# A change to a kernel

A Trainium2 kernel in raw Bass. Each change is traced through the code before it is run; then its result is given, and at the end why.

## The inputs

From the reference program:

~~~python
D_MODEL = 1024
BATCH = 1
SEQ = 512
DEPTH = 1
DEC_BATCH = 8
DEC_SEQ = 4
PAST_LEN = 2048
PAGE_SIZE = 128
EPS = 1e-6
N_MEM = 256
POOL_WINDOWS = (2, 4, 8, 16)
POOL_GROUP = 128
POOL_WIDTH = POOL_GROUP * len(POOL_WINDOWS)
POOL_HIST = max(POOL_WINDOWS) - 1
MLA_HEADS = 8
Q_LORA = 384
KV_LORA = 256
QK_NOPE = 64
QK_ROPE = 32
V_HEAD = 64
ROPE_BASE = 10000.0
ATTN_BLOCK = 128
X_HEADS = 4
X_HEAD_DIM = 128
X_WIDTH = X_HEADS * X_HEAD_DIM
N_BRANCH = 3
SPLITS = (POOL_WIDTH, Q_LORA, KV_LORA, QK_ROPE, X_WIDTH)
IN_WIDTH = sum(SPLITS) + N_BRANCH * D_MODEL
PEER_HEADS = 8
N_KEYS = 128
N_EXPERTS = N_KEYS * N_KEYS
PEER_QDIM = 256
PEER_HALF = PEER_QDIM // 2
PEER_TOPK = 16
PEER_CHUNK = 128
kernel_name = 'pool_mla_memory_peer_hybrid_step'
~~~

The reference program's inputs, by name, type and shape:

~~~text
x_prompt: float32 [1, 512, 1024]
x_sample: float32 [8, 4, 1024]
cache_kv_latent: float32 [1, 160, 128, 256]
cache_k_rope: float32 [1, 160, 128, 32]
state_pool: float32 [1, 8, 15, 512]
cache_mem_k: float32 [1, 8, 256, 4, 128]
cache_mem_v: float32 [1, 8, 256, 4, 128]
page_table: int32 [8, 16]
mem_prompt: float32 [1, 256, 1024]
attn_norm: float32 [1, 1024]
w_in: float32 [1, 1024, 4768]
q_norm: float32 [1, 384]
kv_norm: float32 [1, 256]
w_q_up: float32 [1, 384, 8, 96]
w_uk: float32 [1, 256, 8, 64]
w_uv: float32 [1, 256, 8, 64]
w_pool_grp: float32 [1, 4, 128, 128]
pool_scale: float32 [1, 512]
mem_norm: float32 [1, 1024]
w_mem_k: float32 [1, 1024, 4, 128]
w_mem_v: float32 [1, 1024, 4, 128]
w_pool_out: float32 [1, 512, 1024]
w_mla_out: float32 [1, 512, 1024]
w_x_out: float32 [1, 512, 1024]
w_o: float32 [1, 1024, 1024]
ffn_norm: float32 [1, 1024]
w_peer_q: float32 [1, 1024, 8, 256]
peer_k1: float32 [1, 128, 128]
peer_k2: float32 [1, 128, 128]
peer_u: float32 [1, 16384, 1024]
peer_v: float32 [1, 16384, 1024]
final_norm: float32 [1024]
~~~

## The kernel

This version passes the check below. Parts that the changes do not touch are left out, as marked.

~~~python
from contextlib import ExitStack
import concourse.bass as bass
from concourse import mybir
from concourse.bass import DynSlice, IndirectOffsetOnAxis
ALU = mybir.AluOpType
ACT = mybir.ActivationFunctionType
F32 = mybir.dt.float32
U32 = mybir.dt.uint32
AX_X = mybir.AxisListType.X
P = 128
D = 1024
DK = D // P
EPS = 1e-6
NS = 32
NB = 8
TS = 4
SEQ = 512
NT = NS + SEQ
HALF = NT // 2
TILES = 1 + SEQ // P
# ... lines 21 to 23 left out
H = 8
NOPE, ROPE, VD = 64, 32, 64
# ... lines 26 to 29 left out
PGRP = 4
LATW = KL + ROPE
OFF_U, OFF_CQ, OFF_CKV, OFF_KR, OFF_QX, OFF_G = 0, 512, 896, 1152, 1184, 1696
EH, NKEY, TOPK = 8, 128, 16
# ... lines 34 to 40 stand in the diff
MEM_SCALE = float(XD) ** -0.5
def rows(t):
    return NS if t == 0 else P
def cols(t):
    return slice(0, NS) if t == 0 else slice(NS + (t - 1) * P, NS + t * P)
def slot(t):
    return (t - 1) % TILES
# ... lines 48 to 77 left out
def hybrid_step(nc, x_prompt, x_sample, cache_lat, cache_kr, state_pool, cache_mk, cache_mv, page_table,
# ... lines 79 to 82 left out
    with ExitStack() as ctx:
        sem = lambda name: ctx.enter_context(nc.semaphore(name))
        ARENA = 207 * 1024
        arena = ctx.enter_context(nc.sbuf_tensor("arena", [P, ARENA // 4], F32))
        bank = ctx.enter_context(nc.psum_tensor("bank", [P, 8, 512], F32))
        def at(kb, shape, dt=F32):
            n = 1
            for s in shape:
                n *= s
            a = int(kb * 256)
            assert a == kb * 256 and a + n <= ARENA // 4, (kb, shape)
            v = arena[:, a:a + n]
            if dt != F32:
                v = v.bitcast(dt)
            if len(shape) > 1:
                names = "abcd"[:len(shape)]
                v = v.rearrange(f"p ({' '.join(names)}) -> p {' '.join(names)}",
                                **{n: s for n, s in zip(names, shape)})
            return v
# ... lines 102 to 113 left out
        std = at(4.0625, [16])
        rstd = at(4.125, [16])
        pagetab = at(4.25, [P], mybir.dt.int32)
        gkv = at(4.75, [KL])
        gfin = at(6, [D])
        gffn = at(10, [D])
# ... lines 120 to 177 left out
        prbT = at(176, [2, 4, P])
        otm = at(180, [2, 512])
        wmg = at(62.5, [2, 3, 12, P])
        mgT = at(98.5, [DK, NT])
# ... lines 182 to 225 stand in the diff
        sqrt_done, xs_done, xT_mm, xT_ev = map(sem, ("sqrt_done", "xs_done", "xT_mm", "xT_ev"))
        ld_ring = [sem(f"ld_ring{i}") for i in range(WRING)]
        st_mm, st_ev = sem("st_mm"), sem("st_ev")
        rstd_read, q_sqrt, q_norm_done, kr_done, c_mm, c_ev_d, c_ev_a = map(
            sem, ("rstd_read", "q_sqrt", "q_norm_done", "kr_done", "c_mm", "c_ev_d", "c_ev_a"))
        qu_mm, qu_ev, qu_rope, qt_mm, qt_ev = map(sem, ("qu_mm", "qu_ev", "qu_rope", "qt_mm", "qt_ev"))
        hi_mm, hi_ev, uo_mm, uo_ev, pool_d, pool_mm, pool_ev = map(
            sem, ("hi_mm", "hi_ev", "uo_mm", "uo_ev", "pool_d", "pool_mm", "pool_ev"))
        ld_pool = sem("ld_pool")
        uk_mm, uk_ev, ql_mm, ql_ev = map(sem, ("uk_mm", "uk_ev", "ql_mm", "ql_ev"))
        ld_page = [sem(f"ld_page{i}") for i in range(8)]
        pt_mm, pt_ev, pt_ed, ps_mm, ps_ev, ps_max, ps_exp, pp_mm, pp_ev, pv_free, pv_mm, pv_ev, po_mm, po_ev = map(
            sem, ("pt_mm", "pt_ev", "pt_ed", "ps_mm", "ps_ev", "ps_max", "ps_exp", "pp_mm", "pp_ev", "pv_free",
                  "pv_mm", "pv_ev", "po_mm", "po_ev"))
        so_mm, so_ev, sot_mm, sot_ev = map(sem, ("so_mm", "so_ev", "sot_mm", "sot_ev"))
        ld_sm0 = 16 * PGRP * NB // 2
        (mt_mm, mt_ev, ms_mm, ms_max, ms_exp, mp_mm, mp_ev, mo_mm, mo_ev, mx_mm, mx_ev) = map(
            sem, ("mt_mm", "mt_ev", "ms_mm", "ms_max", "ms_exp", "mp_mm", "mp_ev", "mo_mm", "mo_ev",
                  "mx_mm", "mx_ev"))
        kv_mm, kv_ev, krk_done = sem("kv_mm"), sem("kv_ev"), sem("krk_done")
        (at_mm, at_max, at_exp, at_tm, at_te, at_pv, at_oe, at_xm, at_xe) = map(
            sem, ("at_mm", "at_max", "at_exp", "at_tm", "at_te", "at_pv", "at_oe", "at_xm", "at_xe"))
        ld_mg = [sem(f"ld_mg{i}") for i in range(2)]
        mg_mm, mg_sig, mg_ev = sem("mg_mm"), sem("mg_sig"), sem("mg_ev")
# ... lines 250 to 256 stand in the diff
        v_in = [sem(f"v_in{i}") for i in range(RING)]
        (tk_gap, tk_exp, id_next, id_a, id_b, g_b, gelu_done, w_done, diag_done, u_free, v_free,
         acc_free, h_a, h_b) = map(sem, (
            "tk_gap", "tk_exp", "id_next", "id_a", "id_b", "g_b", "gelu_done", "w_done", "diag_done",
            "u_free", "v_free", "acc_free", "h_a", "h_b"))
        f_sqrt, f_out = sem("f_sqrt"), sem("f_out")
        st_y = [sem("st_y0"), sem("st_y1")]
        stored, st_lat, st_pool = sem("stored"), sem("st_lat"), sem("st_pool")
        dve_chain, act_chain = sem("dve_chain"), sem("act_chain")
        carrier = sem("carrier")
        block = ctx.enter_context(nc.Block())
        @block.sync
        def _(sp):
            n_store = 0
            def store(dst, src):
                nonlocal n_store
                n_store += 1
                sp.dma_start(dst, src).then_inc(stored, 16)
            def load_x(i):
                if i >= 3:
                    sp.wait_ge(xT_mm, 2 * (i - 2))
                dst = xin[:, i % 3]
                if i == 0:
                    sp.dma_start(dst[0:NS], x_sample.rearrange("b t d -> (b t) d")).then_inc(ld_x[0], 16)
                elif i < TILES:
                    sp.dma_start(dst, x_prompt[0, (i - 1) * P:i * P]).then_inc(ld_x[i % 3], 16)
# ... lines 283 to 285 left out
            def load_stream(j):
# ... lines 287 to 290 left out
                if what in ("qkv", "u", "qx"):
                    c += {"qkv": OFF_CQ, "u": OFF_U, "qx": OFF_QX}[what]
                    src = w_in[0][:, c:c + w]
                else:
                    src = (w_mem_k if what == "mk" else w_mem_v)[0].rearrange("d h e -> d (h e)")[:, c:c + w]
                sp.dma_start(wring[:, j % WRING, :, 0:w], src.rearrange("(k p) n -> p k n", p=P)).then_inc(
# ... lines 297 to 308 left out
            sp.dma_start(causal[:], c_causal).then_inc(ld_gain, 16)
            sp.dma_start(smask[0:NS], c_smask).then_inc(ld_gain, 16)
            sp.dma_start(trig[:], c_trig).then_inc(ld_gain, 16)
            sp.dma_start(cntfix[:], c_cnt).then_inc(ld_gain, 16)
            sp.dma_start(iota16[:], c_iota).then_inc(ld_gain, 16)
            sp.dma_start(gq[:], q_norm[0].rearrange("(k p) -> p k", p=P), allow_slow_non_contiguous=True).then_inc(ld_gain, 16)
# ... lines 315 to 321 stand in the diff
            sp.dma_start(wqup[:], w_q_up[0].rearrange("(k p) h e -> p k (h e)", p=P)).then_inc(ld_w, 16)
            sp.dma_start(wuk[:], w_uk[0].rearrange("(k p) h e -> p k (h e)", p=P)).then_inc(ld_w, 16)
            sp.dma_start(wuv[:], w_uv[0].rearrange("(k p) h e -> p k (h e)", p=P)).then_inc(ld_w, 16)
# ... lines 325 to 327 left out
            for k, dst in enumerate((mk_p, mv_p)):
                store(dst[0, 0].rearrange("(m p) h e -> p m (h e)", p=P), mkv[:, k])
            sp.wait_ge(q_norm_done, 10)
            sp.wait_ge(kr_done, 1)
            for dst, src in ((lat_s[0].rearrange("b t c -> (b t) c"), cqkv[0:NS, 0, QL:QL + KL]),
# ... lines 333 to 335 left out
                sp.dma_start(dst, src).then_inc(st_lat, 16)
# ... lines 337 to 344 left out
            def load_group(b, g):
                s = (b % 2) * 4 + g
                if b >= 2:
                    sp.wait_ge(pv_free, 4 * (b - 2) + g + 1)
                for k in range(PGRP):
                    n = b * PAGES + g * PGRP + k
# ... lines 351 to 357 stand in the diff
            sp.wait_ge(pv_mm, NB)
            for b in range(NB):
                if b >= 3:
                    sp.wait_ge(mo_mm, b - 2)
                    sp.wait_ge(mt_mm, 2 * (b - 2))
                for k, src in enumerate((cache_mk, cache_mv)):
                    sp.dma_start(smem[:, b % 3, k], src[0, b].rearrange("(m p) h e -> p m (h e)", p=P)).then_inc(
# ... lines 365 to 381 left out
            sp.dma_start(wo[:], w_o[0].rearrange("(k p) n -> p k n", p=P)).then_inc(ld_wo, 16)
            sp.dma_start(hall[0:NS, slot(0)], x_sample.rearrange("b t d -> (b t) d")).then_inc(ld_wo, 16)
            sp.dma_start(hall[:, 0:TILES - 1], x_prompt[0].rearrange("(t p) d -> p t d", p=P)).then_inc(ld_wo, 16)
            for f in range(2, DK):
                load_merge(f)
            sp.wait_ge(mg_mm, 3 * DK)
# ... lines 388 to 397 stand in the diff
                dst = y_s.rearrange("b t d -> (b t) d") if t == 0 else y_p[0, (t - 1) * P:t * P]
                sp.dma_start(dst, outb[0:rows(t), n % 2]).then_inc(st_y[n % 2], 16)
            sp.wait_ge(st_y[0], 48)
# ... lines 401 to 405 left out
        def _(pool):
            pool.memset(ss[:], 1.0).then_inc(zeroed, 1)
            pool.memset(cqkv[:, 0], 0.0).then_inc(zeroed, 1)
            pool.memset(krp[:], 0.0).then_inc(zeroed, 1)
            pool.memset(uP[:, :, 0:HIST], 0.0).then_inc(zeroed, 1)
            pool.memset(eps[:], EPS).then_inc(zeroed, 1)
# ... lines 412 to 418 stand in the diff
                for g in range(4):
                    s = (b % 2) * 4 + g
                    if b >= 2:
                        pool.wait_ge(pv_free, 4 * (b - 2) + g + 1)
                    for k in range(PGRP):
                        n = b * PAGES + g * PGRP + k
                        page = pool.value_load(pagetab[0:1, n:n + 1], min_val=0, max_val=cache_kr.shape[1] - 1)
                        pool.dma_start(pages[:, s, k, KL:LATW],
                                       cache_kr[0][DynSlice(page, 1)].rearrange("a p c -> (a p) c")).then_inc(
                            u_in[s], 16)
            def gather(ring, land, k, table, ix):
                pool.sem_inc(carrier, 1)
                pool.indirect_dma_start(out=ring[:, k % RING], out_offset=None, in_=table[0],
                                        in_offset=IndirectOffsetOnAxis(ap=ix, axis=0)).then_inc(land[k % RING], 16)
            pool.wait_ge(id_next, 1)
            for k in range(16):
                pool.wait_ge(u_free, k + 1)
                gather(uring, u_in, k, peer_u, idN[:, k:k + 1])
            def half_1(it):
                pool.wait_ge(id_a, it + 1)
                for k in range(16):
                    pool.wait_ge(u_free, it * 32 + (16 + k + 1))
                    gather(uring, u_in, k, peer_u, idA[:, 16 + k:17 + k])
                    pool.wait_ge(v_free, it * 32 + (k + 1 + VCRED))
                    gather(vring, v_in, k, peer_v, idA[:, k:k + 1])
            def half_2(it, last):
                pool.wait_ge(id_b, it + 1)
                if not last:
                    pool.wait_ge(id_next, it + 2)
                for k in range(16):
                    if not last:
                        pool.wait_ge(u_free, it * 32 + (32 + k + 1))
# ... lines 451 to 466 stand in the diff
            half_2(ITS - 1, True)
        @block.tensor
        def _(pe):
            def turn(dst, src, n):
                return pe.transpose(dst, src, eye[0:n, 0:n])
            def sum_k(dst, lhs, rhs, n):
                for k in range(n):
                    last = pe.matmul(dst, lhs(k), rhs(k), start=(k == 0), stop=(k == n - 1))
                return last
# ... lines 476 to 573 left out
            for n in range(2 * PG):
                g, half = n // 2, n % 2
# ... lines 576 to 606 left out
            def page_scores(b, g):
# ... lines 608 to 614 left out
                dst = bank[0:NS, 3 + m % 2, 0:w]
# ... lines 616 to 754 left out
            def att_scores(u):
# ... lines 756 to 758 left out
                dst = bank[:, u % 3, 0:L]
# ... lines 760 to 763 left out
            def att_turn(u):
                L = ATT[u][3]
# ... lines 766 to 804 left out
            for n in range(3 * DK):
# ... lines 806 to 810 left out
                src = (pyT, moT, xoT)[i]
                for half in range(2):
                    span = slice(half * HALF, (half + 1) * HALF)
                    sum_k(bank[:, 4 * (n % 2) + half, 0:HALF], lambda k: wmg[:, f % 2, i, k],
                          lambda k: xnT[:, k, span], DK)
                for half in range(2):
                    span = slice(half * HALF, (half + 1) * HALF)
                    last = sum_k(bank[:, 4 * (n % 2) + 2 + half, 0:HALF], lambda k: wmg[:, f % 2, i, 8 + k],
                                 lambda k: src[:, k, span], 4)
# ... lines 820 to 880 stand in the diff
        def _(act):
            chain = 0
            def link(ins):
                nonlocal chain
                chain += 1
                ins.then_inc(act_chain, 1)
                act.wait_ge(act_chain, chain)
            def copy(dst, src, scale=1.0):
                return act.activation(dst, src, ACT.Copy, scale=scale)
            def root_mean(r, col, src, width):
                link(act.activation(junk[0:r, 0:width], src, ACT.Square, accum_out=ss[0:r, col:col + 1]))
                return act.activation(std[0:r, col:col + 1], ss[0:r, col:col + 1], ACT.Sqrt, scale=1.0 / width,
                                      bias=eps[0:r])
            act.wait_ge(zeroed, 5)
            def squares(i):
                act.wait_ge(ld_x[i % 3], 16 * (i // 3 + 1))
                r = NS if i == 0 else P
                root_mean(r, i, xin[0:r, i % 3], D).then_inc(sqrt_done, 1)
# ... lines 899 to 972 left out
            for c in range(2):
                src = bank[:, 4].rearrange("p (h c b t) -> p c b h t", h=H, c=2, b=NB)[:, c]
# ... lines 975 to 1031 left out
            for n in range(14):
                act.wait_ge(kv_mm, n + 1)
                if n < 2:
                    dst, r = mkT[:, 2 * n:2 * n + 2].rearrange("p a b -> p (a b)"), P
                elif n < 10:
                    dst, r = kT[0:NOPE, n - 2], NOPE
                else:
                    dst, r = vtm[:, n - 10], P
                copy(dst, bank[0:r, n % 8]).then_inc(kv_ev, 1)
            for u in range(len(ATT) + 5):
# ... lines 1042 to 1049 left out
                if 1 <= u <= len(ATT):
                    L = ATT[u - 1][3]
# ... lines 1052 to 1054 left out
                    copy(prbT[:, (u - 1) % 2, 0:L // P].rearrange("p a b -> p (a b)"),
                         bank[:, 3 + (u - 1) % 2, 0:L]).then_inc(at_te, 1)
                for g, (kind, q, _, end) in enumerate(GROUPS):
                    if u - 4 == end + 1:
                        act.wait_ge(at_xm, g + 1)
                        dst = moT if kind == "mla" else xoT
                        copy(dst[:, :, cols(q + 1)], bank[:, 7].rearrange("p (c n) -> p c n", c=4)).then_inc(at_xe, 1)
            for n in range(3 * DK):
                act.wait_ge(mg_mm, n + 1)
                if n >= 2:
# ... lines 1065 to 1097 stand in the diff
                act.activation(gexp[:], top[:], ACT.Exp).then_inc(tk_exp, 1)
            def diagonals(it, b, last_step=False):
                act.wait_ge(w_done, it * 2 + (b + 1))
                for k in range(16):
                    act.wait_ge(v_free, it * 32 + (16 * b + k + 1))
                    act.sem_inc(carrier, 1)
                    act.activation(diag[:, k], ident[:, 1 if last_step else 0], ACT.Copy,
# ... lines 1105 to 1137 stand in the diff
            diagonals(last, 0, True)
            act.wait_ge(u_free, last * 32 + (RING + 32))
            act.activation(act_g[:], act_a[:], ACT.Gelu).then_inc(gelu_done, 1)
            diagonals(last, 1, True)
            for n in range(TILES):
                t = (n + 1) % TILES
                act.wait_ge(acc_free, 2 * ITS + (2 if t == 0 else 0))
                if n >= 1:
                    act.wait_ge(f_out, n)
                root_mean(rows(t), 0, hall[0:rows(t), slot(t)], D).then_inc(f_sqrt, 1)
        @block.vector
        def _(dve):
            chain = 0
            def link(ins):
                nonlocal chain
                chain += 1
                ins.then_inc(dve_chain, 1)
                dve.wait_ge(dve_chain, chain)
            tt, ts, stt = dve.tensor_tensor, dve.tensor_scalar, dve.scalar_tensor_tensor
            dve.wait_ge(zeroed, 5)
            dve.wait_ge(ld_const, 48)
            def scale_x(i):
# ... lines 1160 to 1162 left out
                ts(xin[0:r, i % 3], xin[0:r, i % 3], rstd[0:r, i:i + 1], None, ALU.mult).then_inc(xs_done, 1)
            def out_x(i):
                r = NS if i == 0 else P
                for c in range(2):
                    n = 2 * i + c
                    dve.wait_ge(xT_mm, n + 1)
                    src = bank[:, n % 4].rearrange("p (k r) -> p k r", k=4)[:, :, 0:r]
                    g = (gattn if i < TILES else gmem)[:, 4 * c:4 * c + 4].unsqueeze(2).to_broadcast([P, 4, r])
                    dst = xnT[:, 4 * c:4 * c + 4, cols(i)] if i < TILES else \
                        mnT[:, 4 * c:4 * c + 4, (i - TILES) * P:(i - TILES + 1) * P]
                    tt(dst, src, g, ALU.mult).then_inc(xT_ev, 1)
            for i in range(8):
                if i < 7:
# ... lines 1176 to 1182 stand in the diff
                dve.reciprocal(rstd[0:r, 0:1], std[0:r, 0:1]).then_inc(rstd_read, 1)
                dve.wait_ge(rstd_read, 2 * t + 1)
                ts(cqkv[0:r, t, 0:QL], cqkv[0:r, t, 0:QL], rstd[0:r, 0:1], None, ALU.mult).then_inc(q_norm_done, 1)
                dve.wait_ge(q_sqrt, 2 * t + 2)
                dve.reciprocal(rstd[0:r, 1:2], std[0:r, 0:1]).then_inc(rstd_read, 1)
                dve.wait_ge(rstd_read, 2 * t + 2)
                stt(cqkv[0:r, t, QL:QL + KL], cqkv[0:r, t, QL:QL + KL], rstd[0:r, 1:2], gkv[0:r], ALU.mult,
                    ALU.mult).then_inc(q_norm_done, 1)
            def rope(dst, src, cos, sin, ta, tb):
                half = ROPE // 2
                x1, x2 = src[..., 0:half], src[..., half:ROPE]
# ... lines 1194 to 1201 left out
            for t in range(TILES):
                r = rows(t)
                dve.wait_ge(c_mm, 2 * t + 1)
                src = bank[:, 2 * (t % 2), 0:3 * P].rearrange("p (k r) -> p k r", k=3)[:, :, 0:r]
                tt(qnT[:, :, cols(t)], src, gq.unsqueeze(2).to_broadcast([P, 3, r]), ALU.mult).then_inc(c_ev_d, 1)
# ... lines 1207 to 1304 left out
            for u in range(len(ATT) + 3):
                if u < len(ATT):
# ... lines 1307 to 1312 left out
                    ts(nmax[:, u:u + 1], nmax0[:, u:u + 1], -(MLA_SCALE if kind == "mla" else MEM_SCALE), None,
                       ALU.mult).then_inc(at_max, 1)
                for g, (kind, q, first, end) in enumerate(GROUPS):
                    if u - 3 == end:
# ... lines 1317 to 1322 left out
                        tt(otm[:, g % 2].rearrange("p (h e) -> p h e", h=n),
                           bank[:, 5 + g % 2].rearrange("p (h e) -> p h e", h=n),
                           rinv[:, first:end + 1].unsqueeze(2).to_broadcast([P, n, 512 // n]), ALU.mult).then_inc(at_oe, 1)
            for n in range(3 * DK):
# ... lines 1327 to 1329 left out
                out = mgT[:, f].rearrange("p (a b) -> p a b", a=2)
                if i == 0:
                    if f == 0:
                        dve.wait_ge(st_lat, 16 * 4)
                    tt(out, sig[:, n % 2], bank[:, b:b + 2, 0:HALF], ALU.mult).then_inc(mg_ev, 1)
                    dve.wait_ge(mg_ev, n + 1)
                else:
                    link(tt(mtmp[:], sig[:, n % 2], bank[:, b:b + 2, 0:HALF], ALU.mult))
                    tt(out, out, mtmp[:], ALU.add).then_inc(mg_ev, 1)
                    dve.wait_ge(mg_ev, n + 1)
# ... lines 1340 to 1363 stand in the diff
                step(dve.max(values[:, 0:8], source))
                step(dve.max_index(indices[:, 0:8], values[:, 0:8], source))
                step(dve.match_replace(source, values[:, 0:8], source, NEG))
                step(dve.max(values[:, 8:16], source))
                step(dve.max_index(indices[:, 8:16], values[:, 8:16], source))
            def pick_sides(at_step):
                step(dve.tensor_copy(sc.rearrange("p a b -> p (a b)"),
                                     scores[:, DynSlice(at_step, 1)].rearrange("p x a b -> p (x a b)")))
                for q in range(4):
                    top16(val[:, q], vix[:, q], sc[:, q])
                step(dve.tensor_copy(vixf[:], vix[:]))
            def pick_pairs(n):
# ... lines 1376 to 1380 left out
                tt(top[:], top0[:], top0[:, :, 0:1].to_broadcast([P, 2, 16]), ALU.subtract).then_inc(tk_gap, 1)
# ... lines 1382 to 1385 left out
                for side, pos, dst in ((0, selaf, e1), (1, selbf, e2)):
                    step(tt(onehot[:], pos.rearrange("p a b -> p (a b)").unsqueeze(2).to_broadcast([P, 32, 16]),
                            iota16.unsqueeze(1).to_broadcast([P, 32, 16]), ALU.is_equal))
                    for h in range(2):
                        part = onehot[:, 16 * h:16 * h + 16]
# ... lines 1391 to 1393 left out
                stt(idN[:].rearrange("p (a b) -> p a b", a=2), e1[:], float(NKEY), e2[:], ALU.mult, ALU.add).then_inc(id_next, 1)
# ... lines 1395 to 1399 left out
            def products(land0, h, ready, n, k0=0, k1=16):
                if k0 == 0:
                    dve.wait_ge(ready, n)
                for k in range(k0, k1):
                    dve.wait_ge(u_in[k % RING], land0 + U0 + 16 * (k // RING + 1))
                    dve.tensor_tensor_reduce(uring[:, k % RING], uring[:, k % RING], h[:], 1.0, 0.0, ALU.mult, ALU.add,
                                             act_a[:, k:k + 1]).then_inc(u_free, 1)
            def weights(n, diags, gates):
# ... lines 1408 to 1410 left out
                tt(wts[:], act_g[:], gates, ALU.mult).then_inc(w_done, 1)
            def add_sum(it, b):
                dve.wait_ge(v_free, it * 32 + 16 * (b + 2))
                dve.wait_ge(acc_free, it * 2 + (b + 2))
                if isinstance(it, int):
                    y = hall[:, it % 4 if it < ITS - 1 else slot(0)]
                else:
                    y = hall[:, DynSlice(it % 4, 1)].rearrange("p a d -> p (a d)")
                tt(y, y, bank[:, 2 * b:2 * b + 2].rearrange("p a b -> p (a b)"), ALU.add).then_inc(acc_free, 1)
# ... lines 1420 to 1439 stand in the diff
                add_sum(it, 0)
                dve.wait_ge(w_done, it * 2 + 2)
                hand_over(0)
                products(it * 64 + 64, hA, h_a, it + 2)
                weights(it * 2 + 3, it * 32 + 32, gN[:, 0:16])
# ... lines 1445 to 1451 stand in the diff
            products(last * 64 + 32, hB, h_b, last + 1)
            dve.wait_ge(g_b, last + 1)
            weights(last * 2 + 2, last * 32 + 16, gB[:])
            def final(n):
                t = (n + 1) % TILES
                r = rows(t)
                dve.wait_ge(f_sqrt, n + 1)
                link(dve.reciprocal(rstd[0:r, 8 + n % 2:9 + n % 2], std[0:r, 0:1]))
                if n >= 2:
# ... lines 1461 to 1466 stand in the diff
            add_sum(last, 1)
            final(TILES - 1)
_INS = ["x_prompt", "x_sample", "cache_kv_latent", "cache_k_rope", "state_pool", "cache_mem_k", "cache_mem_v",
        "page_table", "mem_prompt", "attn_norm", "w_in", "q_norm", "kv_norm", "w_q_up", "w_uk", "w_uv",
        "w_pool_grp", "pool_scale", "mem_norm", "w_mem_k", "w_mem_v", "w_pool_out", "w_mla_out", "w_x_out",
        "w_o", "ffn_norm", "w_peer_q", "peer_k1", "peer_k2", "peer_u", "peer_v", "final_norm"]
_OUTS = [(1, SEQ, D), (NB, TS, D), (1, 1, SEQ, KL), (1, 1, SEQ, ROPE), (1, 1, HIST, 512),
# ... lines 1474 to 1516 left out
~~~

## The check

Each version is built for the chip and then run in the instruction-level simulator with its race detector on. The run must end, and the outputs must be finite and agree with the reference within bounds. A version can fail by a data race, a semaphore race, a deadlock, NaN or inf, wrong values, a read of memory that it has not written, or a refusal by the build. The simulator fills memory that was never written with NaN and refuses most reads of bytes that still belong to an earlier tile. The race detector takes semaphore waits and drains, with what follows from them, as order. Queue order serves between TensorE's matmuls and transposes, except in the row-tile case below; on another engine it does not order a compute instruction's write after an earlier compute instruction's read, whatever the distance. It also counts as data races, when nothing orders them, two engines on one PSUM bank and 32-partition quadrant, reads included; two matmuls from different row tiles of one tiling mode into one bank and quadrant; and two Pool instructions in which different Q7 cores both read or both write the same 16 partitions, the cores being counted from each operand's start partition. A wait on an engine's compute instruction covers its earlier compute instructions. Most reads of SBUF or PSUM bytes last written under another tensor's name are refused, padding included.

## Change 1, to the kernel above

~~~diff
--- before.py
+++ after.py
@@ -34,7 +34,9 @@
 ITS = 17
 RING = 8
 VCRED = 16 - RING
-PICK_AT, GELU_AT = 9, 14
+Q_LOADS = [0, 1, 2, 3] + list(range(16))
+EARLY = 4
+Q_STEPS = 6
 PICK_ROW = 10
 NEG = -3.0e38
 MLA_SCALE = float(QD) ** -0.5
@@ -182,44 +184,44 @@
         sig = at(115.5, [2, 2, HALF])
         mtmp = at(119.75, [2, HALF])
         wo = at(122, [DK, D])
-        hall = at(154, [TILES, D])
-        hn = at(174, [TILES, D])
+        hall = at(167, [TILES, D])
+        hn = at(187, [TILES, D])
         hnT = at(20, [DK, NT])
-        wpq = at(37, [4, DK, P])
-        qp = at(53, [2, NT])
-        keysT = at(57.5, [2, P])
-        keys = at(58.5, [2, P])
-        scores = at(60, [ITS, 4, NKEY])
-        uring = at(98.5, [RING, D])
-        vring = at(20, [RING, D])
-        hA, hB = at(131, [D]), at(135, [D])
-        diag = at(139, [16, P])
-        sc = at(147, [4, NKEY])
-        cand = at(149, [2, 256])
-        onehot = at(151, [32, 16])
-        val = at(153, [4, 16])
-        vix = at(153.25, [4, 16], U32)
-        vixf = at(153.5, [4, 16])
-        top, top0 = at(153.75, [2, 16]), at(153.875, [2, 16])
-        sel = at(195, [2, 16], U32)
-        sela = at(195.125, [2, 16], U32)
-        selb = at(195.25, [2, 16], U32)
-        selaf = at(195.375, [2, 16])
-        selbf = at(195.5, [2, 16])
-        e1 = at(195.625, [2, 16])
-        e2 = at(195.75, [2, 16])
-        gexp = at(195.875, [2, 16])
-        gs2 = at(196, [8])
-        gr2 = at(196.125, [8])
-        idN = at(196.25, [32], U32)
-        idA = at(196.375, [32], U32)
-        idB = at(196.5, [16], U32)
-        gN = at(196.625, [32])
-        gB = at(196.75, [16])
-        act_a = at(196.875, [16])
-        act_g = at(197, [16])
-        wts = at(197.125, [16])
-        outb = at(98.5, [2, D])
+        wpq = at(37, [2, DK, P])
+        qp = at(45, [2, NT])
+        keysT = at(49.25, [2, P])
+        keys = at(50.25, [2, P])
+        scores = at(93, [ITS, 4, NKEY])
+        uring = at(61, [RING, D])
+        vring = at(127, [RING, D])
+        hA, hB = at(6, [D]), at(14, [D])
+        diag = at(159, [16, P])
+        sc = at(54.5, [4, NKEY])
+        cand = at(56.5, [2, 256])
+        onehot = at(58.5, [32, 16])
+        val = at(51.25, [4, 16])
+        vix = at(51.5, [4, 16], U32)
+        vixf = at(51.75, [4, 16])
+        top, top0 = at(52.0, [2, 16]), at(52.125, [2, 16])
+        sel = at(52.25, [2, 16], U32)
+        sela = at(52.375, [2, 16], U32)
+        selb = at(52.5, [2, 16], U32)
+        selaf = at(52.625, [2, 16])
+        selbf = at(52.75, [2, 16])
+        e1 = at(52.875, [2, 16])
+        e2 = at(53.0, [2, 16])
+        gexp = at(53.125, [2, 16])
+        gs2 = at(53.25, [8])
+        gr2 = at(53.375, [8])
+        idN = at(53.5, [32], U32)
+        idA = at(53.625, [32], U32)
+        idB = at(53.75, [16], U32)
+        gN = at(53.875, [32])
+        gB = at(54.0, [16])
+        act_a = at(54.125, [16])
+        act_g = at(54.25, [16])
+        wts = at(54.375, [16])
+        outb = at(61, [2, D])
         ld_const, ld_gain, ld_w, ld_state = sem("ld_const"), sem("ld_gain"), sem("ld_w"), sem("ld_state")
         zeroed = sem("zeroed")
         ld_x = [sem(f"ld_x{i}") for i in range(3)]
@@ -250,7 +252,7 @@
         ld_wo, wo_mm, wo_ev = sem("ld_wo"), sem("wo_mm"), sem("wo_ev")
         hn_rep, h_sqrt, h_norm, hT_mm, hT_ev = map(sem, ("hn_rep", "h_sqrt", "h_norm", "hT_mm", "hT_ev"))
         ld_keys, key_mm, key_ev = sem("ld_keys"), sem("key_mm"), sem("key_ev")
-        ld_pq = [sem(f"ld_pq{i}") for i in range(4)]
+        ld_pq = [sem(f"ld_pq{i}") for i in range(2)]
         pq_mm, pq_ev, sc_mm, sc_ev = map(sem, ("pq_mm", "pq_ev", "sc_mm", "sc_ev"))
         u_in = [sem(f"u_in{i}") for i in range(RING)]
         U0 = 16 * PGRP * NB // 2
@@ -315,7 +317,6 @@
             sp.dma_start(pscale[:], pool_scale[0].rearrange("(k p) -> p k", p=P), allow_slow_non_contiguous=True).then_inc(ld_gain, 16)
             sp.dma_start(gkv[:], kv_norm.to_broadcast([P, KL])).then_inc(ld_gain, 16)
             sp.dma_start(gffn[:], ffn_norm.to_broadcast([P, D])).then_inc(ld_gain, 16)
-            sp.dma_start(gfin[:], final_norm.rearrange("(a d) -> a d", a=1).to_broadcast([P, D])).then_inc(ld_gain, 16)
             sp.dma_start(pagetab[0:1], page_table.rearrange("(a b) n -> a (b n)", a=1)).then_inc(ld_gain, 16)
             sp.dma_start(hist[0:NB * HIST], state_pool[0].rearrange("b t c -> (b t) c")).then_inc(ld_state, 16)
             store(pool_s[0][:, 0:HIST - TS], state_pool[0][:, TS:HIST])
@@ -351,7 +352,7 @@
                     page = sp.value_load(pagetab[0:1, n:n + 1], min_val=0, max_val=cache_lat.shape[1] - 1)
                     sp.dma_start(pages[:, s, k, 0:KL],
                                  cache_lat[0][DynSlice(page, 1)].rearrange("a p c -> (a p) c")).then_inc(ld_page[s], 16)
-            sp.wait_ge(ld_gain, 16 * 11)
+            sp.wait_ge(ld_gain, 16 * 10)
             for b in range(NB):
                 for g in range(4):
                     load_group(b, g)
@@ -388,10 +389,12 @@
             sp.dma_start(keys[:, 0], peer_k1[0]).then_inc(ld_keys, 16)
             sp.dma_start(keys[:, 1], peer_k2[0]).then_inc(ld_keys, 16)
             wq = w_peer_q[0].rearrange("(k p) h (a c) -> p k (h a) c", p=P, a=2)
-            for j in range(16):
-                if j >= 4:
-                    sp.wait_ge(pq_mm, j - 3)
-                sp.dma_start(wpq[:, j % 4], wq[:, :, j]).then_inc(ld_pq[j % 4], 16)
+            for i, j in enumerate(Q_LOADS):
+                if i >= 2:
+                    sp.wait_ge(pq_mm, i - 1)
+                sp.dma_start(wpq[:, i % 2], wq[:, :, j]).then_inc(ld_pq[i % 2], 16)
+            sp.wait_ge(w_done, 2 * ITS - 1)
+            sp.dma_start(gfin[:], final_norm.rearrange("(a d) -> a d", a=1).to_broadcast([P, D])).then_inc(ld_gain, 16)
             for n in range(TILES):
                 t = (n + 1) % TILES
                 sp.wait_ge(f_out, n + 1)
@@ -412,7 +415,7 @@
             pool.memset(spare[:, 0:1], 0.0).then_inc(u_free, RING)
             pool.memset(spare[:, 1:2], 0.0).then_inc(v_free, 16)
             pool.memset(spare[:, 2:3], 0.0).then_inc(acc_free, 2)
-            pool.wait_ge(ld_gain, 16 * 11)
+            pool.wait_ge(ld_gain, 16 * 10)
             pool.wait_ge(pool_d, PG)
             pool.wait_ge(qt_mm, 2 * TILES)
             for b in range(NB):
@@ -451,16 +454,7 @@
                         gather(uring, u_in, k, peer_u, idN[:, k:k + 1])
                     pool.wait_ge(v_free, it * 32 + (16 + k + 1 + VCRED))
                     gather(vring, v_in, k, peer_v, idB[:, k:k + 1])
-            pool.wait_ge(id_a, 1)
-            for k in range(16):
-                pool.wait_ge(u_free, 16 + k + 1)
-                gather(uring, u_in, k, peer_u, idA[:, 16 + k:17 + k])
-            pool.wait_ge(pq_mm, 16)
-            for k in range(16):
-                pool.wait_ge(v_free, k + 1 + VCRED)
-                gather(vring, v_in, k, peer_v, idA[:, k:k + 1])
-            half_2(0, False)
-            with nc.gpsimd.Fori(1, ITS - 1) as it:
+            with nc.gpsimd.Fori(0, ITS - 1) as it:
                 half_1(it)
                 half_2(it, False)
             half_1(ITS - 1)
@@ -820,61 +814,87 @@
                 last.then_inc(mg_mm, 1)
             pe.wait_ge(mg_ev, 3 * DK)
             pe.wait_ge(ld_wo, 48)
-            for t in range(TILES + 1):
-                if t < TILES:
-                    for c in range(2):
-                        n = 2 * t + c
-                        if n >= 4:
-                            pe.wait_ge(wo_ev, n - 3)
-                        sum_k(bank[0:rows(t), n % 4], lambda k: mgT[:, k, cols(t)],
-                              lambda k: wo[:, k, c * 512:(c + 1) * 512], DK).then_inc(wo_mm, 1)
-                if t >= 1:
-                    r = rows(t - 1)
-                    pe.wait_ge(h_norm, t)
-                    for c in range(2):
-                        n = 2 * (t - 1) + c
-                        if n >= 4:
-                            pe.wait_ge(hT_ev, n - 3)
-                        for k in range(4):
-                            last = turn(bank[:, 4 + n % 4, k * P:k * P + r],
-                                        hn[0:r, slot(t - 1), (4 * c + k) * P:(4 * c + k + 1) * P], r)
-                        last.then_inc(hT_mm, 1)
+            def resid(i):
+                t = (i + 1) % TILES
+                for c in range(2):
+                    n = 2 * i + c
+                    if n >= 4:
+                        pe.wait_ge(wo_ev, n - 3)
+                    sum_k(bank[0:rows(t), n % 4], lambda k: mgT[:, k, cols(t)],
+                          lambda k: wo[:, k, c * 512:(c + 1) * 512], DK).then_inc(wo_mm, 1)
+            def turn_h(i):
+                r = rows((i + 1) % TILES)
+                pe.wait_ge(h_norm, i + 1)
+                for c in range(2):
+                    n = 2 * i + c
+                    if n >= 4:
+                        pe.wait_ge(hT_ev, n - 3)
+                    for k in range(4):
+                        last = turn(bank[:, 4 + n % 4, k * P:k * P + r], hn[0:r, i, (4 * c + k) * P:(4 * c + k + 1) * P], r)
+                    last.then_inc(hT_mm, 1)
+            resid(0)
+            resid(1)
             pe.wait_ge(ld_keys, 32)
-            pe.wait_ge(wo_ev, 2 * TILES)
             for a in range(2):
-                last = turn(bank[:, 0, a * P:(a + 1) * P], keys[:, a], P)
+                last = turn(bank[:, 7, a * P:(a + 1) * P], keys[:, a], P)
             last.then_inc(key_mm, 1)
+            turn_h(0)
+            pe.wait_ge(hT_ev, 2)
+            for j in range(EARLY):
+                pe.wait_ge(ld_pq[j % 2], 16 * (j // 2 + 1))
+                sum_k(bank[:, 6, j * P:(j + 1) * P], lambda k: wpq[:, j % 2, k], lambda k: hnT[:, k, cols(1)],
+                      DK).then_inc(pq_mm, 1)
             pe.wait_ge(key_ev, 1)
-            pe.wait_ge(hT_ev, 2 * TILES)
-            for j in range(17):
-                if j < 16:
-                    pe.wait_ge(ld_pq[j % 4], 16 * (j // 4 + 1))
-                    if j >= 2:
-                        pe.wait_ge(pq_ev, j - 1)
-                    for half in range(2):
-                        last = sum_k(bank[:, 2 * (j % 2) + half, 0:HALF], lambda k: wpq[:, j % 4, k],
-                                     lambda k: hnT[:, k, half * HALF:(half + 1) * HALF], DK)
-                    last.then_inc(pq_mm, 1)
-                if j >= 1:
-                    i = j - 1
-                    pe.wait_ge(pq_ev, i + 1)
-                    if i >= 2:
-                        pe.wait_ge(sc_ev, i - 1)
-                    for t in range(1, TILES):
-                        pe.matmul(bank[:, 4 + 2 * (i % 2), (t - 1) * P:t * P], qp[:, i % 2, cols(t)],
-                                  keysT[:, i % 2], start=True, stop=True)
-                    pe.matmul(bank[0:NS, 5 + 2 * (i % 2), 0:P], qp[:, i % 2, 0:NS], keysT[:, i % 2],
-                              start=True, stop=True).then_inc(sc_mm, 1)
-            def weigh(it, b):
+            pe.wait_ge(pq_ev, 1)
+            for j in range(EARLY):
+                last = pe.matmul(bank[:, 7, j * P:(j + 1) * P], qp[:, 0, j * P:(j + 1) * P], keysT[:, j % 2],
+                                 start=True, stop=True)
+            last.then_inc(sc_mm, 1)
+            resid(2)
+            pe.wait_ge(sc_ev, 1)
+            turn_h(1)
+            for i in range(3, TILES):
+                resid(i)
+                turn_h(i - 1)
+            turn_h(TILES - 1)
+            def queries(j):
+                i = EARLY + j
+                pe.wait_ge(ld_pq[i % 2], 16 * (i // 2 + 1))
+                pe.wait_ge(pq_ev, j + 1)
+                for half in range(2):
+                    last = sum_k(bank[:, 4 + half, 0:HALF], lambda k: wpq[:, i % 2, k],
+                                 lambda k: hnT[:, k, half * HALF:(half + 1) * HALF], DK)
+                last.then_inc(pq_mm, 1)
+            def key_scores(j):
+                pe.wait_ge(pq_ev, j + 2)
+                pe.wait_ge(sc_ev, j + 1)
+                for t in range(1, TILES):
+                    pe.matmul(bank[:, 6, (t - 1) * P:t * P], qp[:, j % 2, cols(t)], keysT[:, j % 2], start=True, stop=True)
+                pe.matmul(bank[0:NS, 7, 0:P], qp[:, j % 2, 0:NS], keysT[:, j % 2], start=True, stop=True).then_inc(sc_mm, 1)
+            def weigh(it, b, j=None):
                 pe.wait_ge(acc_free, it * 2 + (b + 1))
                 for k in range(16):
+                    if j is not None and k == 5:
+                        queries(j)
+                    if j is not None and k == 10:
+                        key_scores(j)
                     pe.wait_ge(diag_done, it * 32 + (16 * b + k + 1))
                     pe.wait_ge(v_in[k % RING], it * 64 + 16 * (2 * b + k // RING + 1))
                     for c in range(2):
                         last = pe.matmul(bank[:, 2 * b + c], diag[:, k], vring[:, k % RING, c * 512:(c + 1) * 512],
                                          start=(k == 0), stop=(k == 15))
                     last.then_inc(v_free, 1)
-            with nc.tensor.Fori(0, ITS) as it:
+            pe.wait_ge(hT_ev, 2 * TILES)
+            pe.wait_ge(wo_ev, 2 * TILES)
+            for j in range(5):
+                if j < 4:
+                    queries(j)
+                if j >= 1:
+                    key_scores(j - 1)
+            for it in range(Q_STEPS):
+                weigh(it, 0, 4 + 2 * it)
+                weigh(it, 1, 5 + 2 * it)
+            with nc.tensor.Fori(Q_STEPS, ITS) as it:
                 weigh(it, 0)
                 weigh(it, 1)
         @block.scalar
@@ -1065,33 +1085,30 @@
                     act.wait_ge(mg_ev, n - 1)
                 b = 4 * (n % 2)
                 act.activation(sig[:, n % 2], bank[:, b:b + 2, 0:HALF], ACT.Sigmoid).then_inc(mg_sig, 1)
-            for t in range(TILES + 1):
-                if t < TILES:
-                    act.wait_ge(wo_ev, 2 * (t + 1))
-                    if t >= 1:
-                        act.wait_ge(h_norm, t)
-                    root_mean(rows(t), 0, hall[0:rows(t), slot(t)], D).then_inc(h_sqrt, 1)
-                if t >= 1:
-                    r = rows(t - 1)
-                    for c in range(2):
-                        n = 2 * (t - 1) + c
-                        act.wait_ge(hT_mm, n + 1)
-                        copy(hnT[:, 4 * c:4 * c + 4, cols(t - 1)],
-                             bank[:, 4 + n % 4].rearrange("p (k r) -> p k r", k=4)[:, :, 0:r]).then_inc(hT_ev, 1)
-            act.wait_ge(key_mm, 1)
-            copy(keysT.rearrange("p a b -> p (a b)"), bank[:, 0, 0:2 * P]).then_inc(key_ev, 1)
+            def resid_mean(i):
+                t = (i + 1) % TILES
+                act.wait_ge(wo_ev, 2 * (i + 1))
+                if i >= 1:
+                    act.wait_ge(h_norm, i)
+                root_mean(rows(t), 0, hall[0:rows(t), i], D).then_inc(h_sqrt, 1)
+            def turn_h_out(i):
+                t = (i + 1) % TILES
+                r = rows(t)
+                for c in range(2):
+                    n = 2 * i + c
+                    act.wait_ge(hT_mm, n + 1)
+                    copy(hnT[:, 4 * c:4 * c + 4, cols(t)],
+                         bank[:, 4 + n % 4].rearrange("p (k r) -> p k r", k=4)[:, :, 0:r]).then_inc(hT_ev, 1)
             def query_out(j):
-                act.wait_ge(pq_mm, j + 1)
-                if j >= 2:
-                    act.wait_ge(sc_mm, j - 1)
-                copy(qp[:, j % 2].rearrange("p (a b) -> p a b", a=2),
-                     bank[:, 2 * (j % 2):2 * (j % 2) + 2, 0:HALF]).then_inc(pq_ev, 1)
+                act.wait_ge(pq_mm, EARLY + j + 1)
+                act.wait_ge(sc_mm, max(j, 1))
+                copy(qp[:, j % 2].rearrange("p (a b) -> p a b", a=2), bank[:, 4:6, 0:HALF]).then_inc(pq_ev, 1)
             def scores_out(j):
                 pair, s = j // 4, j % 4
-                b = 4 + 2 * (j % 2)
-                act.wait_ge(sc_mm, j + 1)
-                copy(scores[:, 4 * pair:4 * pair + 4, s], bank[:, b].rearrange("p (t k) -> p t k", t=4))
-                copy(scores[32 * pair:32 * pair + 32, ITS - 1, s], bank[0:NS, b + 1, 0:P]).then_inc(
+                t0 = 1 if pair == 0 else 0
+                act.wait_ge(sc_mm, j + 2)
+                copy(scores[:, 4 * pair + t0:4 * pair + 4, s], bank[:, 6, t0 * P:].rearrange("p (t k) -> p t k", k=P))
+                copy(scores[32 * pair:32 * pair + 32, ITS - 1, s], bank[0:NS, 7, 0:P]).then_inc(
                     sc_ev, 1 if j < 15 else 5)
             def picked_exp(n):
                 act.wait_ge(tk_gap, n)
@@ -1105,33 +1122,60 @@
                                    scale=wts[:, k:k + 1]).then_inc(diag_done, 1)
             def tile_copy(dst, it, done):
                 act.sem_inc(carrier, 1)
-                act.activation(dst, hn[:, DynSlice((it + 1) % 4, 1)].rearrange("p a d -> p (a d)") if not isinstance(it, int) else hn[:, slot(0)], ACT.Copy).then_inc(done, 1)
-            def turn_queries(j0, j1):
-                for j in range(j0, j1):
-                    if j < 16:
-                        query_out(j)
-                    if j >= 1:
-                        scores_out(j - 1)
+                if isinstance(it, int):
+                    src = hn[:, (it + 1) % 4 if it < ITS - 2 else slot(0)]
+                else:
+                    src = hn[:, DynSlice((it + 1) % 4, 1)].rearrange("p a d -> p (a d)")
+                act.activation(dst, src, ACT.Copy).then_inc(done, 1)
+            resid_mean(0)
+            act.wait_ge(key_mm, 1)
+            copy(keysT.rearrange("p a b -> p (a b)"), bank[:, 7, 0:2 * P]).then_inc(key_ev, 1)
+            turn_h_out(0)
+            act.wait_ge(pq_mm, EARLY)
+            copy(qp[:, 0, 0:EARLY * P], bank[:, 6]).then_inc(pq_ev, 1)
+            resid_mean(1)
+            act.wait_ge(sc_mm, 1)
+            copy(scores[:, 0].rearrange("p a b -> p (a b)"), bank[:, 7]).then_inc(sc_ev, 1)
+            copy(hA[:], hn[:, 0]).then_inc(h_a, 1)
+            resid_mean(2)
+            turn_h_out(1)
+            picked_exp(1)
+            resid_mean(3)
+            turn_h_out(2)
+            resid_mean(4)
+            turn_h_out(3)
+            turn_h_out(4)
             act.wait_ge(hn_rep, 1)
-            copy(hA[:], hn[:, 0]).then_inc(h_a, 1)
             copy(hB[:], hn[:, 0]).then_inc(h_b, 1)
-            turn_queries(0, PICK_AT)
-            picked_exp(1)
-            turn_queries(PICK_AT, GELU_AT)
+            query_out(0)
+            query_out(1)
+            scores_out(0)
             act.wait_ge(u_free, RING + 16)
             act.activation(act_g[:], act_a[:], ACT.Gelu).then_inc(gelu_done, 1)
-            turn_queries(GELU_AT, 17)
-            def one_step(it):
+            query_out(2)
+            scores_out(1)
+            query_out(3)
+            scores_out(2)
+            scores_out(3)
+            def one_step(it, j=None):
                 diagonals(it, 0)
                 tile_copy(hA[:], it, h_a)
+                if j is not None:
+                    query_out(j)
+                    scores_out(j)
                 picked_exp(it + 2)
                 act.wait_ge(u_free, it * 32 + (RING + 32))
                 act.activation(act_g[:], act_a[:], ACT.Gelu).then_inc(gelu_done, 1)
                 diagonals(it, 1)
                 tile_copy(hB[:], it, h_b)
+                if j is not None:
+                    query_out(j + 1)
+                    scores_out(j + 1)
                 act.wait_ge(u_free, it * 32 + (RING + 48))
                 act.activation(act_g[:], act_a[:], ACT.Gelu).then_inc(gelu_done, 1)
-            with nc.scalar.Fori(0, ITS - 2) as it:
+            for it in range(Q_STEPS):
+                one_step(it, 4 + 2 * it)
+            with nc.scalar.Fori(Q_STEPS, ITS - 2) as it:
                 one_step(it)
             one_step(ITS - 2)
             last = ITS - 1
@@ -1176,7 +1220,7 @@
                     scale_x(i)
                 if i >= 1:
                     out_x(i - 1)
-            dve.wait_ge(ld_gain, 16 * 11)
+            dve.wait_ge(ld_gain, 16 * 10)
             for t in range(TILES):
                 r = rows(t)
                 dve.wait_ge(q_sqrt, 2 * t + 1)
@@ -1340,24 +1384,16 @@
             dve.wait_ge(ld_wo, 48)
             for q in range(1, 4):
                 dve.memset(hall[32 * q:32 * q + 32, slot(0)], 0.0)
-            for t in range(TILES + 1):
-                if t < TILES:
-                    r = rows(t)
-                    for c in range(2):
-                        n = 2 * t + c
-                        dve.wait_ge(wo_mm, n + 1)
-                        part = hall[0:r, slot(t), c * 512:(c + 1) * 512]
-                        tt(part, part, bank[0:r, n % 4], ALU.add).then_inc(wo_ev, 1)
-                if t >= 1:
-                    r = rows(t - 1)
-                    dve.wait_ge(h_sqrt, t)
-                    link(dve.reciprocal(rstd[0:r, t:t + 1], std[0:r, 0:1]))
-                    stt(hn[0:r, slot(t - 1)], hall[0:r, slot(t - 1)], rstd[0:r, t:t + 1], gffn[0:r], ALU.mult, ALU.mult).then_inc(
-                        h_norm, 1)
-            dve.wait_ge(h_norm, 1)
-            for q in range(1, 4):
-                last = dve.tensor_copy(hn[32 * q:32 * q + 32, slot(0)], hn[0:32, slot(0)])
-            last.then_inc(hn_rep, 1)
+            def resid(i):
+                r = rows((i + 1) % TILES)
+                for c in range(2):
+                    n = 2 * i + c
+                    dve.wait_ge(wo_mm, n + 1)
+                    part = hall[0:r, i, c * 512:(c + 1) * 512]
+                    tt(part, part, bank[0:r, n % 4], ALU.add).then_inc(wo_ev, 1)
+                dve.wait_ge(h_sqrt, i + 1)
+                link(dve.reciprocal(rstd[0:r, i:i + 1], std[0:r, 0:1]))
+                stt(hn[0:r, i], hall[0:r, i], rstd[0:r, i:i + 1], gffn[0:r], ALU.mult, ALU.mult).then_inc(h_norm, 1)
             def step(ins):
                 dve.drain()
             def top16(values, indices, source):
@@ -1420,20 +1456,33 @@
             def hand_over(n):
                 dve.tensor_copy(idA[:], idN[:]).then_inc(id_a, 1)
                 dve.tensor_copy(gB[:], gN[:, 16:32]).then_inc(g_b, 1)
-            dve.wait_ge(sc_ev, 4)
+            resid(0)
+            resid(1)
+            dve.wait_ge(sc_ev, 1)
             pick_sides(0)
+            resid(2)
             pick_pairs(1)
             hand_over(1)
+            dve.wait_ge(id_a, 1)
+            dve.tensor_copy(idB[:], idA[:, 16:32]).then_inc(id_b, 1)
+            resid(3)
+            resid(4)
+            dve.wait_ge(h_norm, TILES)
+            for q in range(1, 4):
+                last = dve.tensor_copy(hn[32 * q:32 * q + 32, slot(0)], hn[0:32, slot(0)])
+            last.then_inc(hn_rep, 1)
             products(0, hA, h_a, 1)
             weights(1, None, gN[:, 0:16])
-            dve.wait_ge(id_a, 1)
-            dve.tensor_copy(idB[:], idA[:, 16:32]).then_inc(id_b, 1)
             def one_step(it):
+                first = isinstance(it, int) and it == 0
+                if first:
+                    products(it * 64 + 32, hB, h_b, it + 1, 0, PICK_ROW)
                 dve.wait_ge(w_done, it * 2 + 1)
-                dve.wait_ge(sc_ev, (it + 1) // 4 * 4 + 4)
+                dve.wait_ge(sc_ev, (it + 1) // 4 * 4 + 5)
                 dve.wait_ge(g_b, it + 1)
                 pick_sides(it + 1)
-                products(it * 64 + 32, hB, h_b, it + 1, 0, PICK_ROW)
+                if not first:
+                    products(it * 64 + 32, hB, h_b, it + 1, 0, PICK_ROW)
                 pick_pairs(it + 2)
                 products(it * 64 + 32, hB, h_b, it + 1, PICK_ROW, 16)
                 weights(it * 2 + 2, it * 32 + 16, gB[:])
@@ -1445,7 +1494,8 @@
                 add_sum(it, 1)
                 dve.wait_ge(id_a, it + 2)
                 dve.tensor_copy(idB[:], idA[:, 16:32]).then_inc(id_b, 1)
-            with nc.vector.Fori(0, ITS - 2) as it:
+            one_step(0)
+            with nc.vector.Fori(1, ITS - 2) as it:
                 one_step(it)
             one_step(ITS - 2)
             last = ITS - 1
@@ -1461,6 +1511,7 @@
                     dve.wait_ge(st_y[n % 2], 16 * (n // 2))
                 stt(outb[0:r, n % 2], hall[0:r, slot(t)], rstd[0:r, 8 + n % 2:9 + n % 2], gfin[0:r], ALU.mult,
                     ALU.mult).then_inc(f_out, 1)
+            dve.wait_ge(ld_gain, 16 * 11)
             for n in range(TILES - 1):
                 final(n)
             add_sum(last, 0)
~~~

### Trace

1. The hunks in order:
- Constants: `Q_LOADS` (20 entries), `EARLY` 4, `Q_STEPS` 6.
- Arena: `hall`, `hn`, `scores`, `uring`, `vring`, `hA`, `hB` and the small tiles move.
- Semaphores: `ld_pq` has two members.
- SP: `gfin` is loaded late onto `hA`'s bytes, `ld_gain` waits become 160, and the `wpq` ring has two slots.
- Pool: the peeled step 0 and its `pq_mm` wait go.
- PE: `resid`/`turn_h` are interleaved with early queries (banks 6, 7), then `queries`/`key_scores` (banks 4 to 7) run inside `weigh`.
- ACT: matching copies.
- DVE: `resid`, an early pick, step 0 peeled with `products` first, and `sc_ev` thresholds plus one.

2. Layout. `wpq` 37-45, `qp` 45-49.25, `keysT` 49.25-50.25, `keys` to 51.25, small tiles 51.25-54.4375, `sc` 54.5-56.5, `cand` 56.5-58.5, `onehot` to 60.5, `uring` 61-93, `scores` 93-127 (17 × 2 KiB), `vring` 127-159, `diag` 159-167, `hall` 167-187, `hn` 187-207. The end is 207 × 1024 = 211968 bytes, exactly the unchanged arena. Nothing in this list overlaps.

3. Does `vring` (127-159) overwrite `wo` (122-154) while PE reads it? The old `pool.wait_ge(pq_mm, 16)` is gone. `half_1(0)` first waits `id_a` 1, raised before DVE `resid(3)`. But its k=0 then needs `u_free` 17; the seed is 8, so nine `products` must finish. They follow `resid(4)`, which waited `wo_mm` 10. The wait `u_free, it * 32 + (16 + k + 1)` closes it.

4. Does `scores` hit live `wmg`, `mgT` or `wo`? The early write is slot 0, at 93-95 in `wmg`, after `sc_mm` 1, which follows every merge matmul. Later slots, up to slot 16 at 125-127, wait `sc_mm` 2, and PE reaches that only after `wo_ev` 10. `uring` waits `id_next` 1, also after the merge.

5. Early banks. The keys turn into bank 7 and `turn_h(0)` takes 4 and 5. Four query groups fill bank 6 one after another, so each `start` clears bits only of finished groups. PE waits `key_ev` 1 before scores reuse bank 7. `turn_h(1)` uses 6 and 7 after `pq_ev` 1 and `sc_ev` 1. `turn_h(2)` and `turn_h(3)` use n-3 waits on `hT_ev`, four banks apart. Order closes.

6. Ring of weights: load i waits `pq_mm` i-1, so matmul i-2 has read slot i%2. PE waits 16*(i//2+1): i=4 gives 48, i=19 gives 160, and each member gets ten loads. The next load of a member cannot be in flight before that wait is passed.

7. Query counts. `queries(j)` waits `pq_ev` j+1: j=0 gives 1 (early copy), j=15 gives 16. `query_out(j)` waits `pq_mm` 4+j+1 and `sc_mm` max(j,1), which is `key_scores(j-2)` for `qp[j%2]`. `key_scores(j)` waits `pq_ev` j+2 and `sc_ev` j+1, so banks 6 and 7 have been emptied by `scores_out(j-1)`. All agree.

8. `sc_ev` totals 1 + 15 + 5 = 21. `one_step(it)` waits (it+1)//4*4+5: it=0 gives 5 (`scores_out(3)`), it=3 gives 9, it=11 gives 17, it=15 gives 21. Sixteen is reached at j=14 and 21 at j=15, so 17 means all of pair 3. The j used in steps 0 to 5 are 4 to 15, and each pair is ready before its pick.

9. Can step 0 deadlock? PE at k=10 of `weigh(0,0,4)` waits `pq_ev` 6, for which ACT needs `diagonals(0,0)`, fed by seeded `v_free` 16. ACT `scores_out(4)` needs PE past k=9, hence v gather 9, which stands behind u gather 9 needing `u_free` 26. DVE has given 24, so two more products are needed. DVE runs ten `hB` products first, with `h_b` 1 already raised. Product 9 stands behind v gather 8, which needs `v_free` 17 from PE k=0. No cycle.

10. Second half and middle step. `scores_out(5)` needs v gather 9 of `half_2(0)`, behind `u_free` 42 = 8+32+2. Those two are `hA` products for the next step. Their `h_a` 2 comes from `tile_copy(hA)`, earlier on ACT. At it=3, `pick_sides(4)` waits 9, reached in step 1, so the `hB` products follow. `half_2`'s `id_next` comes before the DVE waits for `picked_exp`, itself behind `scores_out` of `weigh(it,0)`, which needs only `half_1`. No cycle.

11. Prologue: ACT `resid_mean(1)` follows the early query copy, which needs PE `turn_h(0)` and `h_norm` 1. DVE `resid(0)` gives that before `resid(1)` waits `h_sqrt` 2. `picked_exp(1)` stands after `turn_h_out(1)`; PE `turn_h(1)` has `h_norm` 2 and `sc_ev` 1. It proceeds.

12. Is `act_a` overwritten before Gelu reads it, now that `products` precedes `w_done` 1? The wait would be in `weights`, lines 1408 to 1410, left out; its second-step use has the same need.

13. `gfin` over `hA`: `w_done` 33 is raised by the `weights` of step 15, after the last `hA` products and `tile_copy`. Gains now number 10, then 11, and DVE waits 176 before `final`. `outb` over `uring`: ACT waits all `u_free` before any `f_sqrt`, which DVE waits for.

14. `tile_copy`: int it gives (it+1)%4 and it=15 gives slot 4. `hn` replication waits `h_norm` 5. ACT `hA` reads `hn[:, 0]` after `h_norm` 1; `hB` waits `hn_rep`.

15. Do new `hall` bytes 167-187, under a DMA, meet `prbT` (176-180) and `otm` (180-184)? The SP wait ahead of that load is in lines 365 to 381, left out. What lay at 14-18 (`hB`) and 194-207 (`hn`) is also left out. If `hB` lies on a scratch tile such as `junk`, the final `root_mean` comes after the full `u_free` wait. These stay unproved, not shown wrong.

16. The riskiest printed access, v gathers over `wo`, is closed by `u_free` 17. Counts, banks and loop dependencies balance. The remaining doubt is the `hall` DMA against attention tiles. The forecast is a pass.

Verdict before the run: it passes the check (chance of passing: 73 in 100).

### Result

The version passed the check.

## Why change 1 passed

A near version deadlocked:

~~~text
DeadlockException: Deadlock detected!
simulate(): machine quiescent with 46 timeline(s) still parked — deadlock:
  core 0 I-11740: parked on SemWait { wait: SyncWait { sync_type: semaphore, id: 101, ant_name: Some("ld_gain"), wait_mode: sem_ge_imm, wait_value: Some(176), wait_reg: None }, receive_overhead_ns: 11 }
  core 0 I-2097: parked on SemWait { wait: SyncWait { sync_type: semaphore, id: 101, ant_name: Some("ld_gain"), wait_mode: sem_ge_imm, wait_value: Some(176), wait_reg: None }, receive_overhead_ns: 8 }
[cut]
~~~

From that version to this one:

~~~diff
--- before.py
+++ after.py
@@ -416,5 +416,5 @@
             pool.memset(spare[:, 1:2], 0.0).then_inc(v_free, 16)
             pool.memset(spare[:, 2:3], 0.0).then_inc(acc_free, 2)
-            pool.wait_ge(ld_gain, 16 * 11)
+            pool.wait_ge(ld_gain, 16 * 10)
             pool.wait_ge(pool_d, PG)
             pool.wait_ge(qt_mm, 2 * TILES)
@@ -1221,5 +1221,5 @@
                 if i >= 1:
                     out_x(i - 1)
-            dve.wait_ge(ld_gain, 16 * 11)
+            dve.wait_ge(ld_gain, 16 * 10)
             for t in range(TILES):
                 r = rows(t)
~~~

Moving the `gfin` load could most easily have broken the early `ld_gain` waits. Eleven loads used to raise `ld_gain` in the prologue. With `gfin` gone from there, ten remain, so the semaphore stops at 160. The eleventh increment now stands behind `sp.wait_ge(w_done, 2 * ITS - 1)`, which is 33. The DVE reaches 33 only in the `weights` of step 15, long after its own prologue wait.

The near version differs only in `pool.wait_ge(ld_gain, 16 * 11)` and `dve.wait_ge(ld_gain, 16 * 11)`. Both ask for 176 too early: `gfin` needs `w_done`, `w_done` needs the DVE, and the DVE needs `gfin`. The Pool waits for the same increment. The message shows two instructions parked on `ld_gain` with `wait_value: Some(176)`. They are likely these two, since it names no engine and is cut.

In this version SP, Pool and DVE wait for 160, which the ten prologue loads supply. Only the added `dve.wait_ge(ld_gain, 16 * 11)` before `final` asks for 176, and step 15 lies before it on that queue. The rule comes from the code and the message: a threshold must be reachable from increments that do not depend on the wait itself or on what stands behind it on the waiter's queue. The same 176 in the kernel before the change was protected by the prologue `gfin` load.

The trace in hindsight. The forecast was right. Step 13 came nearest: "Gains now number 10, then 11", with `w_done` 33 in step 15 and 176 asked before `final`. It never spelled out the cycle that a Pool or DVE prologue wait left at 176 would make; step 1 only lists the waits as 160.

The recount gives `sc_ev` 21 in total, `u_free` 552 at the end, and ten loads per `wpq` slot.

Steps 12 and 15 rested on left-out lines: the wait in `weights`, the SP wait before the `hall` load, and the old tiles under `hB` and `hn`. The pass settles these doubts for the simulator only; on the chip they are not run.

To carry over. When a load is moved behind a late wait but keeps a shared counting semaphore, recount every wait on that semaphore on each engine. Check that no wait the late increment depends on still asks for the old total.
